# A change to a kernel

A Trainium2 kernel in raw Bass for eight cores. Each change is traced through the code before it is run; then its result is given, and at the end why.

## The inputs

From the reference program:

~~~python
D_MODEL = 2048
BATCH = 4
SEQ = 2048
DEPTH = 1
DEC_BATCH = 128
DEC_SEQ = 4
PAST_LEN = 16384
PAGE_SIZE = 128
CHUNK = 128
HEAD_DIM_A = 128
D_A = D_MODEL
H_A = D_A // HEAD_DIM_A
D_B = D_MODEL
K_CONV = 31
D_FF = 5632
EPS = 1e-6
SPLITS = (D_A, 2 * D_A, 2 * D_A + D_B, 2 * D_A + 2 * D_B, 2 * D_A + 2 * D_B + D_MODEL)
D_IN = 2 * D_A + 2 * D_B + 2 * D_MODEL
kernel_name = "hybrid_gmlp_conformer_conv_decode_step"
def setup_inputs(seed: int = 0) -> dict:
    key = jax.random.key(seed)
    ks = jax.random.split(key, 24)
    f32 = jnp.float32
    def nrm(k, shape, scale):
        return jax.random.normal(k, shape, f32) * scale
    def gain(k, shape):
        return 1.0 + 0.02 * jax.random.normal(k, shape, f32)
    L = DEPTH
    return {
        "x_prompt": nrm(ks[0], (BATCH, SEQ, D_MODEL), 1.0),
        "x_sample": nrm(ks[1], (DEC_BATCH, DEC_SEQ, D_MODEL), 1.0),
        "cache_conv": nrm(ks[2], (L, DEC_BATCH, K_CONV - 1, D_B), 0.5),
        "ffn1_norm": gain(ks[3], (L, D_MODEL)),
        "ffn1_w_gu": nrm(ks[4], (L, D_MODEL, 2 * D_FF), D_MODEL ** -0.5),
        "ffn1_w_down": nrm(ks[5], (L, D_FF, D_MODEL), D_FF ** -0.5),
        "mix_norm": gain(ks[6], (L, D_MODEL)),
        "w_in": nrm(ks[7], (L, D_MODEL, D_IN), D_MODEL ** -0.5),
        "w_s": nrm(ks[8], (L, H_A, CHUNK, CHUNK), CHUNK ** -0.5),
        "b_s": gain(ks[9], (L, H_A, CHUNK)),
        "ln_v_g": gain(ks[10], (L, D_A)),
        "ln_v_b": nrm(ks[11], (L, D_A), 0.02),
        "w_pa": nrm(ks[12], (L, D_A, D_MODEL), D_A ** -0.5),
        "w_dw": nrm(ks[13], (L, K_CONV, D_B), K_CONV ** -0.5),
        "b_dw": nrm(ks[14], (L, D_B), 0.02),
        "ln_c_g": gain(ks[15], (L, D_B)),
        "ln_c_b": nrm(ks[16], (L, D_B), 0.02),
        "w_pb": nrm(ks[17], (L, D_B, D_MODEL), D_B ** -0.5),
        "w_out": nrm(ks[18], (L, D_MODEL, D_MODEL), D_MODEL ** -0.5),
        "ffn2_norm": gain(ks[19], (L, D_MODEL)),
        "ffn2_w_gu": nrm(ks[20], (L, D_MODEL, 2 * D_FF), D_MODEL ** -0.5),
        "ffn2_w_down": nrm(ks[21], (L, D_FF, D_MODEL), D_FF ** -0.5),
        "final_norm": gain(ks[22], (D_MODEL,)),
    }
~~~

## The kernel

This version passes the check below. Parts that the changes do not touch are left out, as marked.

~~~python
import numpy as np
import concourse.bass as bass
import concourse.mybir as mybir
from concourse.bass_utils import run_bass_kernel_spmd
F32 = mybir.dt.float32
BF16 = mybir.dt.bfloat16
AF = mybir.ActivationFunctionType
ALU = mybir.AluOpType
D = 2048
KC = 16
DFF = 5632
NT = 1118
NB = 1088
EPS = 1e-6
ENGS = ["pe", "act", "dve", "pool", "sp"]
SEG_A = [(0, 364), (364, 364), (728, 390)]
SEG_B = [(0, 364), (364, 364), (728, 360)]
XOFF = [0, 23296, 46592]
PV_F1, PV_MIX, PV_F2, PV_FIN, PV_LCG, PV_LCB, PV_LVG, PV_LVB = range(8)
PV_BDW = 8 * 16
NPV = 8 * 16 + 64
NSLOT = 4
SLOT_B = 8192
SKEW = 3
OFF_PV = 0
OFF_ONES = OFF_PV + NPV * 4
OFF_EPS = OFF_ONES + 256
OFF_WST = OFF_EPS + 16
OFF_MS = OFF_WST + 4096
OFF_MSKC = OFF_MS + 2048
OFF_VST = OFF_MSKC + 128
OFF_MV = OFF_VST + 1728
OFF_RS = OFF_MV + 80
OFF_NM = OFF_RS + 48
OFF_SLOTS = 9280
assert OFF_NM + 48 <= OFF_SLOTS
OFF_A = OFF_SLOTS + NSLOT * SLOT_B
OFF_V = OFF_A
OFF_US = OFF_A + 36864
OFF_B = OFF_A + 71680
OFF_T = OFF_B + 71552
T_BYTES = 27520
ARENA_B = OFF_T + T_BYTES
class Plan:
    def __init__(self):
        self.q = {e: [] for e in ENGS}
        self.n = {e: 0 for e in ENGS}
        self.waited = {e: {} for e in ENGS}
        self.dcnt = {}
        self.needed = {e: set() for e in ENGS}
    def wait(self, eng, ev):
        if ev is None:
            return
        k, v = ev
        if self.waited[eng].get(k, 0) >= v:
            return
        self.waited[eng][k] = v
        if k in self.needed:
            self.needed[k].add(v)
        self.q[eng].append(("wait", k, v))
    def op(self, eng, fn, deps=()):
        for d in deps:
            self.wait(eng, d)
        self.n[eng] += 1
        self.q[eng].append(("op", fn, self.n[eng]))
        return (eng, self.n[eng])
    def dma(self, eng, out, in_, semkey, deps=()):
        for d in deps:
            self.wait(eng, d)
        c = self.dcnt.get(semkey, 0) + 16
        self.dcnt[semkey] = c
        self.q[eng].append(("dma", out, in_, semkey))
        return (semkey, c)
    def last(self, eng):
        return (eng, self.n[eng]) if self.n[eng] > 0 else None
class Ring:
    def __init__(self, items):
        self.items = items
        self.i = 0
        self.free = [[] for _ in items]
    def get(self):
        idx = self.i % len(self.items)
        self.i += 1
        return idx, self.items[idx], list(self.free[idx])
    def release(self, idx, events):
        self.free[idx] = [e for e in events if e is not None]
def build_program():
    nc = bass.Bass("TRN2", target_bir_lowering=False)
    def din(name, shape):
        return nc.dram_tensor(name, shape, F32, kind="ExternalInput").ap()
    def dout(name, shape):
        return nc.dram_tensor(name, shape, F32, kind="ExternalOutput").ap()
    xin = [din("xin%d" % s, [128, KC, SEG_A[s][1]]) for s in range(3)]
    cache = din("cache", [16, 30, D])
    cachep = din("cachep", [128, KC, 4, 128])
    pv_d = din("pv", [128, NPV])
    mskc_d = din("mskc", [128, 32])
    wp_d = din("wp", [128, KC, 144])
    maskt_d = din("maskt", [128, 128])
    masks_d = din("masks", [94, 64])
    wst_d = din("wst", [128, 16, 128])
    wcol_d = din("wcol", [94, 16, 4])
    bsr_d = din("bsr", [1, D])
    lnvg_d = din("lnvg", [1, D])
    lnvb_d = din("lnvb", [1, D])
    w_gu1 = din("w_gu1", [44, 128, 4096])
    w_dn1 = din("w_dn1", [32, 128, 2816])
    w_v = din("w_v", [8, 128, 4096])
    w_u = din("w_u", [8, 128, 4096])
# ... lines 110 to 112 left out
    w_out = din("w_out", [8, 128, 4096])
    w_gu2 = din("w_gu2", [44, 128, 4096])
    w_dn2 = din("w_dn2", [32, 128, 2816])
    y_o = dout("y", [128, KC, NB])
    vlast_o = dout("vlast", [128, D])
    vsamp_o = dout("vsamp", [64, D])
    cst_o = dout("cst", [128, KC, 94])
    csso_o = dout("csso", [16, 26, D])
    xsp = [nc.dram_tensor("xsp%d" % s, [128, KC, SEG_A[s][1]], F32, kind="Internal").ap() for s in range(3)]
    gd = nc.dram_tensor("gd", [KC, 128, 4, 280], BF16, kind="Internal").ap()
    cd = nc.dram_tensor("cd", [KC, 128, 4, 272], BF16, kind="Internal").ap()
    P = Plan()
    with nc.sbuf_tensor("arena", [128, ARENA_B // 4], F32) as arena, \
            nc.psum_tensor("ps", [128, 8, 512], F32) as ps:
        def view(off, shape, dt=F32):
            esz = 4 if dt == F32 else 2
            n = int(np.prod(shape))
            a = arena[:, off // 4:(off + n * esz) // 4]
            if dt != F32:
                a = a.bitcast(dt)
            if len(shape) == 2:
                a = a.rearrange("p (a b) -> p a b", a=shape[0])
            elif len(shape) == 3:
                a = a.rearrange("p (a b c) -> p a b c", a=shape[0], b=shape[1])
            return a
        PV = view(OFF_PV, [NPV])
        ONES = view(OFF_ONES, [128], BF16)
        EPSV = view(OFF_EPS, [4])
        WST = view(OFF_WST, [16, 128], BF16)
        MS = view(OFF_MS, [16, 64], BF16)
        MSKC = view(OFF_MSKC, [32])
        VST = view(OFF_VST, [9, 48])
        MV = view(OFF_MV, [9, 2])
        RS = view(OFF_RS, [9])
        NM = view(OFF_NM, [9])
        slots = [view(OFF_SLOTS + i * SLOT_B, [4096], BF16) for i in range(NSLOT)]
        X1 = [view(OFF_A + XOFF[s], [KC, SEG_A[s][1]]) for s in range(3)]
        X2 = [view(OFF_B + XOFF[s], [KC, SEG_B[s][1]]) for s in range(3)]
        H = view(OFF_B, [KC, NT], BF16)
        HID1 = view(OFF_B + 35776, [11, NT], BF16)
        CN = view(OFF_B + 35776, [KC, NB], BF16)
        H2 = view(OFF_US, [KC, NB], BF16)
        HID2 = view(OFF_A, [11, NB], BF16)
        V = view(OFF_V, [9, D], BF16)
        MM_ = view(OFF_V, [KC, NB], BF16)
        US = view(OFF_US, [KC, NB], BF16)
        RSTD = view(OFF_T, [1120])
        SQR = Ring([view(OFF_T + 4480 + i * 784, [392], BF16) for i in range(4)])
        TMPS = Ring([view(OFF_T + 7616 + i * 1568, [392]) for i in range(3)])
        banks = Ring([ps[:, b, :] for b in range(6)])
        stat_banks = Ring([ps[:, b, :] for b in (6, 7)])
        wring = Ring(slots)
        def mm(out, lhsT, rhs, start, stop, deps=()):
            return P.op("pe", lambda e: e.matmul(out, lhsT, rhs, start=start, stop=stop), deps)
        def act(out, in_, func, deps=(), **kw):
            return P.op("act", lambda e: e.activation(out=out, in_=in_, func=func, **kw), deps)
        def tt(out, in0, in1, op, deps=()):
            return P.op("dve", lambda e: e.tensor_tensor(out=out, in0=in0, in1=in1, op=op), deps)
        def ts(out, in0, s1, s2, op0, op1, deps=()):
            return P.op("dve", lambda e: e.tensor_scalar(out=out, in0=in0, scalar1=s1, scalar2=s2,
                                                         op0=op0, op1=op1), deps)
        def stt(out, in0, scalar, in1, op0, op1, deps=()):
            return P.op("dve", lambda e: e.scalar_tensor_tensor(out=out, in0=in0, scalar=scalar, in1=in1,
                                                                op0=op0, op1=op1), deps)
        def recip(out, in_, deps=()):
            return P.op("dve", lambda e: e.reciprocal(out=out, in_=in_), deps)
        def memset(out, val, deps=()):
            return P.op("dve", lambda e: e.memset(out, val), deps)
        def pvc(g, k):
            return PV[:, g * 16 + k:g * 16 + k + 1]
        def wload(src, n, after=()):
            idx, slot, free = wring.get()
            ev = P.dma("pool", slot[:, 0:n], src, "w%d" % idx, deps=free + list(after))
            return idx, slot, ev
        def wk(slot):
            return slot[:, 0:4096].rearrange("p (k n) -> p k n", n=256)
        e_ones = memset(ONES, 1.0)
        e_eps = memset(EPSV, EPS)
        e_mv = memset(MV, 1.0)
        x_ev = {}
        def load_tokens(s):
            for g in range(4):
                x_ev[(s, g)] = P.dma("sp", X1[s][:, 4 * g:4 * g + 4, :], xin[s][:, 4 * g:4 * g + 4, :],
                                     "x%d_%d" % (s, g))
        load_tokens(0)
        ev_pv = P.dma("sp", PV, pv_d, "c_pv")
        load_tokens(1)
        load_tokens(2)
        def rms_steps(gidx, Xs, Hout, segs, s, xdep, out):
            x0, n = segs[s]
            st = {}
            def square(k):
                si, sq, sfree = SQR.get()
                ea = act(sq[:, 0:n], Xs[s][:, k, 0:n], AF.Square, deps=[xdep(s, k)] + sfree)
                st[k] = (si, sq, ea)
            def step(k):
                def run():
                    if k == 0:
                        bi, bk, bfree = stat_banks.get()
                        st["bank"] = (bi, bk)
                        for q in range(3):
                            square(q)
                    else:
                        bfree = []
                    if k + 3 < KC:
                        square(k + 3)
                    si, sq, ea = st[k]
                    bi, bk = st["bank"]
                    lm = mm(bk[:, 0:n], ONES, sq[:, 0:n], k == 0, k == KC - 1, deps=[ea, e_ones] + bfree)
                    SQR.release(si, [lm])
                    st["mm"] = lm
                return run
            def finish():
                bi, bk = st["bank"]
                ea = act(RSTD[:, x0:x0 + n], bk[:, 0:n], AF.Sqrt, deps=[st["mm"], e_eps], bias=EPSV[:, 0:1],
                         scale=1.0 / D)
                stat_banks.release(bi, [ea])
                er = recip(RSTD[:, x0:x0 + n], RSTD[:, x0:x0 + n], deps=[ea])
                for k in range(KC):
                    o = Hout[:, k, x0:x0 + n] if Hout is not None else Xs[s][:, k, 0:n]
                    out[(s, k)] = stt(o, Xs[s][:, k, 0:n], pvc(gidx, k), RSTD[:, x0:x0 + n], ALU.mult, ALU.mult,
                                      deps=[er, ev_pv])
            return [step(k) for k in range(KC)] + [finish]
        def run_steps(steps, n):
            for _ in range(min(n, len(steps))):
                steps.pop(0)()
        def ffn(w_gu, w_dn, segs, Hv, HID, Xs, hready, seg_steps, tail_steps, dn_seg, x_final, hook):
            hid = {}
            hid_free = {0: None, 1: None, 2: None}
            def unit(slot, lev, jj, s, steps):
                x0, n = segs[s]
                W = wk(slot)
                gi_, bg, gfree = banks.get()
                ui_, bu, ufree = banks.get()
                lg = lu = None
                for k in range(KC):
                    lg = mm(bg[:, 0:n], W[:, k, 0:128], Hv[:, k, x0:x0 + n], k == 0, k == KC - 1,
                            deps=[lev, hready[(s, k)]] + (gfree if k == 0 else []))
                ti, tmp, tfree = TMPS.get()
                ea = act(tmp[:, 0:n], bg[:, 0:n], AF.Silu, deps=[lg] + tfree)
                banks.release(gi_, [ea])
                run_steps(steps, 3)
                for k in range(KC):
                    lu = mm(bu[:, 0:n], W[:, k, 128:256], Hv[:, k, x0:x0 + n], k == 0, k == KC - 1,
                            deps=(ufree if k == 0 else []))
                ed = tt(HID[:, jj, x0:x0 + n], tmp[:, 0:n], bu[:, 0:n], ALU.mult, deps=[ea, lu, hid_free[s]])
                banks.release(ui_, [ed])
                TMPS.release(ti, [ed])
                hid[s] = ed
                run_steps(steps, 3)
                return lu
            def down(W, m, mi, s, lev):
                x0, n = segs[s]
                bi, bk, bfree = banks.get()
                ld = None
                for jj in range(11):
                    ld = mm(bk[:, 0:n], W[:, jj, mi * 128:(mi + 1) * 128], HID[:, jj, x0:x0 + n], jj == 0, jj == 10,
                            deps=[lev, hid[s]] + (bfree if jj == 0 else []))
                ed = stt(Xs[s][:, m, 0:n], bk[:, 0:n], 0.5, Xs[s][:, m, 0:n], ALU.mult, ALU.add, deps=[ld])
                banks.release(bi, [ed])
                hid_free[s] = ld
                return ld, ed
            for gi in range(4):
                if gi == 0:
                    held = []
                    for jj in range(SKEW):
                        held.append(wload(w_gu[jj], 4096, after=hook("w", jj)))
                    for s in range(3):
                        for jj in range(SKEW):
                            wi, slot, lev = held[jj]
                            lu = unit(slot, lev, jj, s, seg_steps.get(s + 1, []) if s < 2 else [])
                            if s == 2:
                                wring.release(wi, [lu])
                        if s < 2:
                            run_steps(seg_steps.get(s + 1, []), 99)
                for jj in range(SKEW if gi == 0 else 0, 11):
                    wi, slot, lev = wload(w_gu[gi * 11 + jj], 4096)
                    lu = None
                    for s in range(3):
                        lu = unit(slot, lev, jj, s, [])
                    wring.release(wi, [lu])
                nm = 8 if gi < 3 else 8 - dn_seg
                for mp in range(nm):
                    wi, slot, lev = wload(w_dn[gi * 8 + mp], 2816)
                    W = slot[:, 0:2816].rearrange("p (j n) -> p j n", n=256)
                    ld = None
                    for mi in range(2):
                        for s in range(3):
                            ld, ed = down(W, mp * 2 + mi, mi, s, lev)
                            if gi == 3:
                                x_final[(s, mp * 2 + mi)] = ed
                    wring.release(wi, [ld])
                hook("g", gi)
                if gi == 3:
                    held = []
                    for mp in range(nm, 8):
                        held.append((mp,) + wload(w_dn[gi * 8 + mp], 2816))
                    for s in range(3):
                        for (mp, wi, slot, lev) in held:
                            W = slot[:, 0:2816].rearrange("p (j n) -> p j n", n=256)
                            for mi in range(2):
                                ld, ed = down(W, mp * 2 + mi, mi, s, lev)
                                x_final[(s, mp * 2 + mi)] = ed
                                if s > 0:
                                    run_steps(tail_steps[s - 1], 3)
                            if s == 2:
                                wring.release(wi, [ld])
                        if s > 0:
                            run_steps(tail_steps[s - 1], 99)
                        hook("s", s)
        h1 = {}
        steps1 = {s: rms_steps(PV_F1, X1, H, SEG_A, s, lambda s_, k: x_ev[(s_, k // 4)], h1) for s in range(3)}
        x1f = {}
        hm = {}
        stepsm = {s: rms_steps(PV_MIX, X1, H, SEG_A, s, lambda s_, k: x1f[(s_, k)], hm) for s in range(3)}
        sp_ev = {}
        DN_SEG = 3
        cst = {}
        def hook1(what, i):
            if what == "w":
                return [] if i == 0 else [x_ev[(i - 1, 3)]]
            if what == "g" and i == 0:
                o = OFF_T + 12320
                WSTT = view(o, [16, 128])
                MT = view(o + 8192, [128])
                MSK = view(o + 8704, [64])
                WCOL = view(o + 8960, [16, 4])
                g_ev = P.last("pe")
                c_ev = None
                for dst, src in ((MSKC, mskc_d), (MT, maskt_d), (MSK[0:94], masks_d), (WCOL[0:94], wcol_d),
                                 (WSTT, wst_d)):
                    c_ev = P.dma("sp", dst, src, "c1", deps=[g_ev])
                cst["ev"] = c_ev
                cst["v"] = (WSTT, MT, MSK, WCOL)
                P.dma("sp", csso_o, cache[:, 4:30, :], "o_csso")
            if what == "g" and i == 1:
                WSTT, MT, MSK, WCOL = cst["v"]
                tt(WST, WSTT, MT.unsqueeze(1).to_broadcast([128, 16, 128]), ALU.mult, deps=[cst["ev"]])
                cst["done"] = tt(MS[0:94].rearrange("p h (i s) -> p h i s", s=16),
                                 WCOL[0:94].unsqueeze(3).to_broadcast([94, 16, 4, 16]),
                                 MSK[0:94].rearrange("p (i s) -> p i s", s=16).unsqueeze(1)
                                 .to_broadcast([94, 16, 4, 16]), ALU.mult)
            if what == "g" and i == 3:
                m1 = 16 - 2 * DN_SEG
                for s in range(3):
                    sp_ev[(s, 0)] = P.dma("sp", xsp[s][:, 0:m1, :], X1[s][:, 0:m1, :], "xsa%d" % s,
                                          deps=[x1f[(s, m1 - 1)]])
            if what == "s":
                m1 = 16 - 2 * DN_SEG
                sp_ev[(i, 1)] = P.dma("sp", xsp[i][:, m1:16, :], X1[i][:, m1:16, :], "xsb%d" % i,
                                      deps=[x1f[(i, 15)]])
            return []
        run_steps(steps1[0], 99)
        ffn(w_gu1, w_dn1, SEG_A, H, HID1, X1, h1, {1: steps1[1], 2: steps1[2]}, stepsm, DN_SEG, x1f, hook1)
        o = OFF_US
        WD = []
        for _i in range(2):
            WD.append(view(o, [4, 9, 128], BF16)); o += 9216
        CNPR = Ring([view(o + i * 2176, [4, 272], BF16) for i in range(2)]); o += 4352
        WPR = Ring([view(o + i * 576, [144]) for i in range(3)]); o += 1728
        GS = [view(o + i * 1024, [4, 8, 16], BF16) for i in range(3)]; o += 3072
        GPB = [view(o + i * 2240, [4, 280], BF16) for i in range(2)]; o += 4480
        assert o <= OFF_US + 34816
        TSR = Ring([view(OFF_T + 7616 + i * 1568, [392]) for i in range(3)])
        GP = [view(OFF_T + 12320 + i * 2240, [4, 280], BF16) for i in range(3)]
        GTF = [view(OFF_T + 19040 + i * 376, [94]) for i in range(2)]
        e_gpz = None
        for i in range(3):
            e_gpz = memset(GP[i][:, 0:2, 0:1], 0.0, deps=[cst["done"]])
        gp_free = [[], [], []]
        gtf_free = [[], []]
        gpb_free = [[], []]
        gs_free = [[], [], []]
        wd_free = [[], []]
        gl = {}
        sh = {}
        x1_dead = []
        def glu_unit(c, slot, lev, s, steps):
            x0, n = SEG_A[s]
            W = wk(slot)
            bbi, bb, bbfree = banks.get()
            ai, ba, afree = banks.get()
            lb = la = None
            for k in range(KC):
                lb = mm(bb[:, 0:n], W[:, k, 128:256], H[:, k, x0:x0 + n], k == 0, k == KC - 1,
                        deps=[lev, hm[(s, k)]] + (bbfree if k == 0 else []))
            ti, tsg, tfree = TSR.get()
            ea = act(tsg[:, 0:n], bb[:, 0:n], AF.Sigmoid, deps=[lb] + tfree)
            banks.release(bbi, [ea])
            run_steps(steps, 3)
            for k in range(KC):
                la = mm(ba[:, 0:n], W[:, k, 0:128], H[:, k, x0:x0 + n], k == 0, k == KC - 1,
                        deps=(afree if k == 0 else []))
            G = GP[c % 3]
            np_ = n if s < 2 else 296
            q0 = 8 + x0 // 4
            eg = tt(G[:, :, q0:q0 + np_ // 4].rearrange("p r q -> p q r"),
                    tsg[:, 0:np_].rearrange("p (q r) -> p q r", r=4),
                    ba[:, 0:np_].rearrange("p (q r) -> p q r", r=4), ALU.mult, deps=[ea, la] + gp_free[c % 3])
            if s == 2:
                tt(G[:, :, 264:280], tsg[:, 296:360].rearrange("p (r s) -> p r s", s=16),
                   ba[:, 296:360].rearrange("p (r s) -> p r s", s=16), ALU.mult)
                tt(G[:, 2:4, 0:1], tsg[:, 360:362].rearrange("p (r s) -> p r s", s=1),
                   ba[:, 360:362].rearrange("p (r s) -> p r s", s=1), ALU.mult)
                tt(G[:, :, 1:8].rearrange("p r q -> p q r"), tsg[:, 362:390].rearrange("p (q r) -> p q r", r=4),
                   ba[:, 362:390].rearrange("p (q r) -> p q r", r=4), ALU.mult)
                eg = tt(GTF[c % 2], tsg[:, 266:360], ba[:, 266:360], ALU.mult, deps=gtf_free[c % 2])
                gl[c] = eg
            banks.release(ai, [eg])
            TSR.release(ti, [eg])
            run_steps(steps, 3)
            return la
        def glu_out(c):
            ev = P.dma("sp", gd[c], GP[c % 3], "gw%d" % (c % 3), deps=[gl[c]])
            gp_free[c % 3] = [ev]
            od = P.dma("sp", cst_o[:, c, :], GTF[c % 2], "o_cst%d" % (c % 2))
            gtf_free[c % 2] = [od]
            r = None
            for j in range(4):
                r = P.dma("sp", GPB[c % 2][32 * j:32 * j + 32], gd[c].rearrange("(g c) j n -> j c g n", g=4)[j],
                          "gr%d" % (c % 2), deps=[ev] + gpb_free[c % 2] + x1_dead)
            sh[c] = r
        def conv_weights(c):
            wi, wp, wfree = WPR.get()
            wev = P.dma("sp", wp, wp_d[:, c, :], "wp%d" % wi, deps=wfree + x1_dead)
            e = None
            for h in range(2):
                e = tt(WD[c % 2][:, 2 * h:2 * h + 2].rearrange("p g b (i c) -> p (g b i) c", c=32),
                       MSKC.unsqueeze(1).to_broadcast([128, 72, 32]),
                       wp[:, 72 * h:72 * h + 72].unsqueeze(2).to_broadcast([128, 72, 32]), ALU.mult,
                       deps=[wev] + wd_free[c % 2] + x1_dead)
            WPR.release(wi, [e])
            gsev = P.dma("pool", GS[c % 3], cachep[:, c].rearrange("p g (q s) -> p g q s", s=16), "gs%d" % (c % 3),
                         deps=gs_free[c % 3] + x1_dead)
            return e, gsev
        cw = {}
        cn_ev = {}
        def conv(c):
            e_w, e_gs = cw[c]
            ci, cnp, cfree = CNPR.get()
            ev = ls = None
            Wd, G, S = WD[c % 2], GPB[c % 2], GS[c % 3]
            for g in range(4):
                bi, bk, bfree = banks.get()
                for b in range(9):
                    mm(bk[:, 0:256], Wd[:, g, b, :], G[:, g, b:b + 256], b == 0, b == 8,
                       deps=[e_w, sh[c]] + (bfree if b == 0 else []))
                for b in range(9):
                    rhs = S[:, g, b, :] if b < 8 else G[:, g, 264:280]
                    ls = mm(bk[:, 256:272], Wd[:, g, b, :], rhs, b == 0, b == 8, deps=[e_gs])
                ev = act(cnp[:, g, :], bk[:, 0:272], AF.Identity, deps=[ls] + cfree,
                         bias=PV[:, PV_BDW + 4 * c + g:PV_BDW + 4 * c + g + 1], scale=1.0)
                banks.release(bi, [ev])
            wd_free[c % 2] = [ls]
            gpb_free[c % 2] = [ls]
            gs_free[c % 3] = [ls]
            wv = P.dma("sp", cd[c], cnp, "cw%d" % ci, deps=[ev])
            CNPR.release(ci, [wv])
            r = None
            for g in range(4):
                r = P.dma("sp", CN[32 * g:32 * g + 32, c].rearrange("p (i n) -> p i n", n=272),
                          cd[c].rearrange("(i c) g n -> g c i n", i=4)[g], "cr%d" % (c % 4), deps=[wv])
            cn_ev[c] = r
        held = [wload(w_glu[c], 4096) for c in range(SKEW)]
        for s in range(3):
            for c in range(SKEW):
                wi, slot, lev = held[c]
                la = glu_unit(c, slot, lev, s, stepsm[2])
                if s == 2:
                    wring.release(wi, [la])
                    if c == 0:
                        x1_dead = [hm[(0, 15)], hm[(1, 15)], hm[(2, 15)]] + list(sp_ev.values())
                    cw[c] = conv_weights(c) if c < 2 else None
                    if c < 2:
                        glu_out(c)
            if s == 0:
                run_steps(stepsm[2], 99)
        conv(0)
        cw[2] = conv_weights(2)
        glu_out(2)
        conv(1)
        for c in range(SKEW, KC):
            wi, slot, lev = wload(w_glu[c], 4096)
            cw[c] = conv_weights(c)
            la = None
            for s in range(3):
                la = glu_unit(c, slot, lev, s, [])
            wring.release(wi, [la])
            glu_out(c)
            conv(c - 1)
        conv(KC - 1)
        MEAN = view(OFF_T, [NB])
        RSC = view(OFF_T + 4352, [NB])
        SQC = Ring([view(OFF_T + 8704 + i * 768, [384], BF16) for i in range(6)])
        TBR = Ring([view(OFF_US + i * 4352, [NB]) for i in range(8)])
        TBR.free = [[wd_free[0][0], wd_free[1][0]] + [cn_ev[c] for c in range(KC)] for _ in range(8)]
        BSB = view(OFF_T + 19328, [D])
        bs_ev = P.dma("sp", BSB, bsr_d.to_broadcast([128, D]), "bs", deps=gp_free[0] + gp_free[1] + gp_free[2]
                      + gtf_free[0] + gtf_free[1])
        def rowsum(q):
            def run():
                rbi, rbk, rbfree = banks.get()
                erw = mm(rbk[:, 0:512], ONES, WST[:, 4 * q:4 * q + 4, :].rearrange("p a b -> p (a b)"), True, True,
                         deps=rbfree + [cst["done"]])
                for hh in range(4):
                    h = 4 * q + hh
                    e = stt(BSB[:, h * 128:(h + 1) * 128], rbk[:, hh * 128:(hh + 1) * 128], pvc(PV_LVB, h),
                            BSB[:, h * 128:(h + 1) * 128], ALU.mult, ALU.add, deps=[erw, bs_ev])
                banks.release(rbi, [e])
            return run
        t_dead = [gl[KC - 1], hm[(2, 15)]]
        lnst = {}
        def ln_square(s, k):
            x0, n = SEG_B[s]
            si, sq, sfree = SQC.get()
            ea = act(sq[:, 0:n], CN[:, k, x0:x0 + n], AF.Square, deps=[cn_ev[k]] + t_dead + sfree)
            lnst[(s, k)] = (si, sq, ea)
        def ln_step(s, k):
            def run():
                x0, n = SEG_B[s]
                f1 = f2 = []
                if k == 0:
                    b1, s1, f1 = stat_banks.get()
                    b2, s2, f2 = stat_banks.get()
                    lnst[s] = (b1, s1, b2, s2)
                    for q in range(3):
                        ln_square(s, q)
                if k + 3 < KC:
                    ln_square(s, k + 3)
                b1, s1, b2, s2 = lnst[s]
                si, sq, ea = lnst[(s, k)]
                mm(s1[:, 0:n], ONES, CN[:, k, x0:x0 + n], k == 0, k == KC - 1, deps=[cn_ev[k]] + f1)
                lq = mm(s2[:, 0:n], ONES, sq[:, 0:n], k == 0, k == KC - 1, deps=[ea] + f2)
                SQC.release(si, [lq])
                if k == KC - 1:
                    m_, r_ = MEAN[:, x0:x0 + n], RSC[:, x0:x0 + n]
                    e1 = ts(m_, s1[:, 0:n], 1.0 / D, 0.0, ALU.mult, ALU.add, deps=[lq])
                    stat_banks.release(b1, [e1])
                    e2 = stt(r_, m_, -1.0, m_, ALU.mult, ALU.mult, deps=[e1])
                    e3 = stt(r_, s2[:, 0:n], 1.0 / D, r_, ALU.mult, ALU.add, deps=[e2])
                    stat_banks.release(b2, [e3])
                    lnst["e3"] = e3
            return run
        def ln_root():
            e4 = act(RSC, RSC, AF.Sqrt, deps=[lnst["e3"], e_eps], bias=EPSV[:, 0:1], scale=1.0)
            lnst["e5"] = recip(RSC, RSC, deps=[e4])
        def nothing():
            pass
        pend = []
        cn_fin = {}
        def ln_apply(k):
            def run():
                ti, tb, tfree = TBR.get()
                e6 = tt(tb, CN[:, k, :], MEAN, ALU.subtract, deps=[lnst["e5"]] + tfree)
                e7 = tt(tb, tb, RSC, ALU.mult, deps=[e6])
                pend.append((k, ti, tb, e7))
            return run
        def ln_silu(ks):
            def run():
                for (kk, tj, tbb, e) in [p_ for p_ in pend if p_[0] in ks]:
                    act(CN[:, kk, 0:1024].rearrange("p (q r) -> p r q", r=4),
                        tbb.rearrange("p (r n) -> p r n", n=272)[:, :, 0:256], AF.Silu, deps=[e],
                        scale=pvc(PV_LCG, kk), bias=pvc(PV_LCB, kk))
                    e9 = act(CN[:, kk, 1024:1088].rearrange("p (r s) -> p r s", s=16),
                             tbb.rearrange("p (r n) -> p r n", n=272)[:, :, 256:272], AF.Silu, deps=[e],
                             scale=pvc(PV_LCG, kk), bias=pvc(PV_LCB, kk))
                    TBR.release(tj, [e9])
                    cn_fin[kk] = e9
            return run
# ... lines 582 to 589 left out
        vt = [(t, 128, t * 128) for t in range(8)] + [(8, 94, 1024)]
        v_wait = x1_dead
        st_ev = {}
        v_stats = []
        def v_stat(t, rows, nb, eg):
            e = P.op("dve", lambda e, t=t, rows=rows, nb=nb: e.bn_stats(
                out=VST[0:rows, t, nb * 6:nb * 6 + 6], in_=V[0:rows, t, nb * 256:(nb + 1) * 256]), deps=[eg])
            if nb == 7:
                st_ev[t] = P.op("dve", lambda e, t=t, rows=rows: e.bn_aggr(out=MV[0:rows, t, :],
                                                                           in_=VST[0:rows, t, :]),
                                deps=[e, e_mv])
        for nb in range(8):
            wi, slot, lev = wload(w_v[nb], 4096)
            W = wk(slot)
# ... lines 604 to 629 left out
        VT = [view(OFF_US + 6272 + i * 8192, [D]) for i in range(2)]
        LNG = view(OFF_US + 6272 + 16384, [D])
        LNB = [view(OFF_US + 6272 + 24576, [992]), view(OFF_T + 12800, [1056])]
# ... lines 633 to 642 left out
        def v_out(vtile, rows, out, e_in, key):
            e1 = tt(vtile[0:rows], vtile[0:rows], LNG[0:rows], ALU.mult, deps=[e_in, ln_ev])
            tt(vtile[0:rows, 0:992], vtile[0:rows, 0:992], LNB[0][0:rows], ALU.add, deps=[e1])
            e2 = tt(vtile[0:rows, 992:2048], vtile[0:rows, 992:2048], LNB[1][0:rows], ALU.add, deps=[e1])
            return P.dma("sp", out, vtile[0:rows], key, deps=[e2])
# ... lines 648 to 654 left out
        us_after = []
        def u_unit(c, W, ci, s, lev):
            x0, n = SEG_B[s]
            bi, bk, bfree = banks.get()
            lm = None
            for k in range(KC):
                lm = mm(bk[:, 0:n], W[:, k, ci * 128:(ci + 1) * 128], H[:, k, x0:x0 + n], k == 0, k == KC - 1,
                        deps=[lev] + (bfree if k == 0 else []))
            u_ev[c] = act(U32[c % 2][:, x0:x0 + n], bk[:, 0:n], AF.Gelu_apprx_tanh, deps=[lm] + u_free[c % 2])
            banks.release(bi, [u_ev[c]])
            return lm
# ... lines 666 to 693 left out
        for cp_ in range(8):
            wi, slot, lev = wload(w_u[cp_], 4096)
            W = wk(slot)
# ... lines 697 to 710 left out
        SAR = Ring([view(OFF_T + i * 1472, [364]) for i in range(2)])
        SBR = Ring([view(OFF_T + 2944 + i * 1472, [364]) for i in range(2)])
        TAR = Ring([(view(OFF_T + 5888 + i * 2944, [364]), view(OFF_T + 7360 + i * 2944, [364])) for i in range(2)])
# ... lines 714 to 716 left out
        for c in range(KC):
# ... lines 718 to 721 left out
            for s in range(3):
# ... lines 723 to 751 left out
                m_ev = tt(MM_[:, c, x0:x0 + n], ta[:, 0:n], tb[:, 0:n], ALU.add, deps=[e1, e2])
            wring.release(w2i, [lgb])
            wring.release(w1i, [lya])
        rl = {}
        for mg in range(4):
            for s in range(3):
                rl[(s, mg)] = P.dma("sp", X2[s][:, 4 * mg:4 * mg + 4, :],
                                    xsp[s][:, 4 * mg:4 * mg + 4, 0:SEG_B[s][1]], "xr%d_%d" % (s, mg),
                                    deps=[lya, lyb, lgb, sp_ev[(s, 0)], sp_ev[(s, 1)]])
        x2f = {}
        h2 = {}
        steps2 = {s: rms_steps(PV_F2, X2, H2, SEG_B, s, lambda s_, k: x2f[(s_, k)], h2) for s in range(3)}
        def out_unit(W, mi, m, s, lev):
            x0, n = SEG_B[s]
            bi, bk, bfree = banks.get()
            lm = None
            for k in range(KC):
                lm = mm(bk[:, 0:n], W[:, k, mi * 128:(mi + 1) * 128], MM_[:, k, x0:x0 + n], k == 0, k == KC - 1,
                        deps=[lev, m_ev] + (bfree if k == 0 else []))
            x2f[(s, m)] = tt(X2[s][:, m, :], bk[:, 0:n], X2[s][:, m, :], ALU.add, deps=[lm, rl[(s, m // 4)]])
            banks.release(bi, [x2f[(s, m)]])
            return lm
        OUT_SEG = 3
        for mp in range(8 - OUT_SEG):
            wi, slot, lev = wload(w_out[mp], 4096)
            lm = None
            for mi in range(2):
                for s in range(3):
                    lm = out_unit(wk(slot), mi, mp * 2 + mi, s, lev)
            wring.release(wi, [lm])
        held = [(mp,) + wload(w_out[mp], 4096) for mp in range(8 - OUT_SEG, 8)]
        for s in range(3):
            for (mp, wi, slot, lev) in held:
                for mi in range(2):
                    lm = out_unit(wk(slot), mi, mp * 2 + mi, s, lev)
                    if s > 0:
                        run_steps(steps2[s - 1], 3)
                if s == 2:
                    wring.release(wi, [lm])
            if s > 0:
                run_steps(steps2[s - 1], 99)
        x3f = {}
        yf = {}
        stepsf = {s: rms_steps(PV_FIN, X2, None, SEG_B, s, lambda s_, k: x3f[(s_, k)], yf) for s in range(3)}
        def hook2(what, i):
            return []
        ffn(w_gu2, w_dn2, SEG_B, H2, HID2, X2, h2, {1: steps2[2]}, stepsf, 3, x3f, hook2)
        run_steps(stepsf[2], 99)
        for s in range(3):
            x0, n = SEG_B[s]
            for g in range(4):
                P.dma("sp", y_o[:, 4 * g:4 * g + 4, x0:x0 + n], X2[s][:, 4 * g:4 * g + 4, :], "o_y",
                      deps=[yf[(s, 4 * g + 3)]])
        for ok_ in sorted(k for k in P.dcnt if k.startswith("o_")):
            P.wait("sp", (ok_, P.dcnt[ok_]))
        dkeys = sorted(P.dcnt.keys())
        import contextlib
        with contextlib.ExitStack() as stack:
            esem = {e: stack.enter_context(nc.semaphore("s_" + e)) for e in ("pe", "act", "dve", "pool")}
            dsem = {k: stack.enter_context(nc.semaphore("d_" + k)) for k in dkeys}
            block = stack.enter_context(nc.Block())
            sigval = {}
            for e in ("pe", "act", "dve", "pool"):
                need = sorted(P.needed[e])
                sigval[e] = {idx: i + 1 for i, idx in enumerate(need)}
            def emit(eng, e):
                for item in P.q[eng]:
                    if item[0] == "wait":
                        k, v = item[1], item[2]
                        if k in esem:
                            e.wait_ge(esem[k], sigval[k][v])
                        else:
                            e.wait_ge(dsem[k], v)
                    elif item[0] == "op":
                        ins = item[1](e)
                        idx = item[2]
                        if eng in sigval and idx in sigval[eng]:
                            ins.then_inc(esem[eng], 1)
                    else:
                        ins = e.dma_start(out=item[1], in_=item[2])
                        ins.then_inc(dsem[item[3]], 16)
            @block.tensor
            def _(e):
                emit("pe", e)
            @block.scalar
            def _(e):
                emit("act", e)
            @block.vector
            def _(e):
                emit("dve", e)
            @block.gpsimd
            def _(e):
                emit("pool", e)
            @block.sync
            def _(e):
                emit("sp", e)
    return nc
_CACHE = {}
def _consts():
    jj = np.arange(128)
    maskt = (jj[:, None] <= jj[None, :]).astype(np.float32)
    p = np.arange(64)
    pj, ps_ = p // 16, p % 16
    masks = np.zeros((94, 64), np.float32)
    masks[0:64] = ((ps_[:, None] == ps_[None, :]) & (pj[:, None] <= pj[None, :])).astype(np.float32)
    mskc = np.tile(np.eye(32, dtype=np.float32), (4, 1))
    return maskt, masks, mskc
def _pack_cols(ws, tiles):
    out = np.empty((len(tiles), 128, 4096), np.float32)
    for t, ranges in enumerate(tiles):
        blk = np.concatenate([ws[a][:, c0:c0 + n] for (a, c0, n) in ranges], axis=1)
        out[t] = blk.reshape(16, 128, 256).transpose(1, 0, 2).reshape(128, 4096)
    return out
def _pack_down(w):
    out = np.empty((32, 128, 2816), np.float32)
    for g in range(4):
        for mp in range(8):
            blk = w[g * 1408:(g + 1) * 1408, mp * 256:(mp + 1) * 256]
            out[g * 8 + mp] = blk.reshape(11, 128, 256).transpose(1, 0, 2).reshape(128, 2816)
    return out
def _pack_taps(wd):
    wp = np.zeros((4, 32, KC, 4, 9, 4), np.float32)
    w = wd.reshape(31, KC, 4, 32)
    for j in range(4):
        for b in range(9):
            for i in range(4):
                k = 4 * b + j - i - 2
                if 0 <= k <= 30:
                    wp[j, :, :, :, b, i] = w[k].transpose(2, 0, 1)
    return wp.reshape(128, KC, 144)
def _pack_cache(cc):
    out = np.zeros((4, 32, KC, 4, 8, 16), np.float32)
    c = cc.reshape(16, 30, KC, 4, 32)
    for j in range(4):
        for q in range(8):
            rr = 4 * q + j - 2
            if rr >= 0:
                out[j, :, :, :, q, :] = c[:, rr].transpose(3, 1, 2, 0)
    return out.reshape(128, KC, 4, 128)
def kernel(x_prompt, x_sample, cache_conv, ffn1_norm, ffn1_w_gu, ffn1_w_down, mix_norm,
# ... lines 892 to 894 left out
    A = lambda a: np.ascontiguousarray(np.asarray(a, dtype=f32))
# ... lines 896 to 904 left out
    pv[:, PV_BDW:] = np.tile(A(b_dw[0]).reshape(64, 32).T, (4, 1))
# ... lines 906 to 912 left out
        "wp": _pack_taps(A(w_dw[0])),
# ... lines 914 to 937 left out
        cc = cache_conv[0, c * 16:(c + 1) * 16]
# ... lines 939 to 942 left out
    R = res.results
# ... lines 944 to 964 left out
~~~

## The check

Each version is built for the chip and then run in the instruction-level simulator with its race detector on. The run must end, and the outputs must be finite and agree with the reference within bounds. A version can fail by a data race, a semaphore race, a deadlock, NaN or inf, wrong values, a read of memory that it has not written, or a refusal by the build. The simulator fills memory that was never written with NaN and refuses most reads of bytes that still belong to an earlier tile.

## Change 1, to the kernel above

~~~diff
--- before.py
+++ after.py
@@ -28,7 +28,7 @@
 OFF_WST = OFF_EPS + 16
 OFF_MS = OFF_WST + 4096
 OFF_MSKC = OFF_MS + 2048
-OFF_VST = OFF_MSKC + 128
+OFF_VST = OFF_MSKC + 64
 OFF_MV = OFF_VST + 1728
 OFF_RS = OFF_MV + 80
 OFF_NM = OFF_RS + 48
@@ -140,7 +140,8 @@
         EPSV = view(OFF_EPS, [4])
         WST = view(OFF_WST, [16, 128], BF16)
         MS = view(OFF_MS, [16, 64], BF16)
-        MSKC = view(OFF_MSKC, [32])
+        MSKC = view(OFF_MSKC, [32], BF16)
+        WP = view(OFF_T + 19840, [KC, 144], BF16)
         VST = view(OFF_VST, [9, 48])
         MV = view(OFF_MV, [9, 2])
         RS = view(OFF_RS, [9])
@@ -190,14 +191,12 @@
         e_eps = memset(EPSV, EPS)
         e_mv = memset(MV, 1.0)
         x_ev = {}
-        def load_tokens(s):
+        def load_tokens(s, after=()):
             for g in range(4):
                 x_ev[(s, g)] = P.dma("sp", X1[s][:, 4 * g:4 * g + 4, :], xin[s][:, 4 * g:4 * g + 4, :],
-                                     "x%d_%d" % (s, g))
+                                     "x%d_%d" % (s, g), deps=after)
         load_tokens(0)
         ev_pv = P.dma("sp", PV, pv_d, "c_pv")
-        load_tokens(1)
-        load_tokens(2)
         def rms_steps(gidx, Xs, Hout, segs, s, xdep, out):
             x0, n = segs[s]
             st = {}
@@ -236,7 +235,7 @@
         def run_steps(steps, n):
             for _ in range(min(n, len(steps))):
                 steps.pop(0)()
-        def ffn(w_gu, w_dn, segs, Hv, HID, Xs, hready, seg_steps, tail_steps, dn_seg, x_final, hook):
+        def ffn(w_gu, w_dn, segs, Hv, HID, Xs, hready, seg_steps, tail_steps, dn_seg, x_final, hook, first_order):
             hid = {}
             hid_free = {0: None, 1: None, 2: None}
             def unit(slot, lev, jj, s, steps):
@@ -277,14 +276,17 @@
                     held = []
                     for jj in range(SKEW):
                         held.append(wload(w_gu[jj], 4096, after=hook("w", jj)))
-                    for s in range(3):
-                        for jj in range(SKEW):
-                            wi, slot, lev = held[jj]
-                            lu = unit(slot, lev, jj, s, seg_steps.get(s + 1, []) if s < 2 else [])
-                            if s == 2:
-                                wring.release(wi, [lu])
-                        if s < 2:
-                            run_steps(seg_steps.get(s + 1, []), 99)
+                        hook("wl", jj, held[jj][2])
+                    for (s, jj) in first_order:
+                        wi, slot, lev = held[jj]
+                        if (s, jj) == (1, 0):
+                            run_steps(seg_steps.get(1, []), 99)
+                        if (s, jj) == (2, 0):
+                            run_steps(seg_steps.get(2, []), 99)
+                        nxt = 1 if (s, jj) in first_order[:first_order.index((1, 0))] else 2
+                        lu = unit(slot, lev, jj, s, seg_steps.get(nxt, []) if s < 2 else [])
+                        if s == 2:
+                            wring.release(wi, [lu])
                 for jj in range(SKEW if gi == 0 else 0, 11):
                     wi, slot, lev = wload(w_gu[gi * 11 + jj], 4096)
                     lu = None
@@ -328,9 +330,11 @@
         sp_ev = {}
         DN_SEG = 3
         cst = {}
-        def hook1(what, i):
+        def hook1(what, i, ev=None):
             if what == "w":
                 return [] if i == 0 else [x_ev[(i - 1, 3)]]
+            if what == "wl" and i < 2:
+                load_tokens(i + 1, [ev])
             if what == "g" and i == 0:
                 o = OFF_T + 12320
                 WSTT = view(o, [16, 128])
@@ -339,7 +343,7 @@
                 WCOL = view(o + 8960, [16, 4])
                 g_ev = P.last("pe")
                 c_ev = None
-                for dst, src in ((MSKC, mskc_d), (MT, maskt_d), (MSK[0:94], masks_d), (WCOL[0:94], wcol_d),
+                for dst, src in ((MT, maskt_d), (MSK[0:94], masks_d), (WCOL[0:94], wcol_d),
                                  (WSTT, wst_d)):
                     c_ev = P.dma("sp", dst, src, "c1", deps=[g_ev])
                 cst["ev"] = c_ev
@@ -352,6 +356,9 @@
                                  WCOL[0:94].unsqueeze(3).to_broadcast([94, 16, 4, 16]),
                                  MSK[0:94].rearrange("p (i s) -> p i s", s=16).unsqueeze(1)
                                  .to_broadcast([94, 16, 4, 16]), ALU.mult)
+            if what == "g" and i == 2:
+                P.dma("pool", MSKC, mskc_d, "c_wp", deps=[cst["done"]])
+                cst["wp"] = P.dma("pool", WP, wp_d, "c_wp")
             if what == "g" and i == 3:
                 m1 = 16 - 2 * DN_SEG
                 for s in range(3):
@@ -363,15 +370,15 @@
                                       deps=[x1f[(i, 15)]])
             return []
         run_steps(steps1[0], 99)
-        ffn(w_gu1, w_dn1, SEG_A, H, HID1, X1, h1, {1: steps1[1], 2: steps1[2]}, stepsm, DN_SEG, x1f, hook1)
+        ffn(w_gu1, w_dn1, SEG_A, H, HID1, X1, h1, {1: steps1[1], 2: steps1[2]}, stepsm, DN_SEG, x1f, hook1,
+            [(0, 0), (0, 1), (1, 0), (1, 1), (0, 2), (1, 2), (2, 0), (2, 1), (2, 2)])
         o = OFF_US
         WD = []
         for _i in range(2):
             WD.append(view(o, [4, 9, 128], BF16)); o += 9216
         CNPR = Ring([view(o + i * 2176, [4, 272], BF16) for i in range(2)]); o += 4352
-        WPR = Ring([view(o + i * 576, [144]) for i in range(3)]); o += 1728
         GS = [view(o + i * 1024, [4, 8, 16], BF16) for i in range(3)]; o += 3072
-        GPB = [view(o + i * 2240, [4, 280], BF16) for i in range(2)]; o += 4480
+        GPB = [view(o + i * 2240, [4, 280], BF16) for i in range(3)]; o += 6720
         assert o <= OFF_US + 34816
         TSR = Ring([view(OFF_T + 7616 + i * 1568, [392]) for i in range(3)])
         GP = [view(OFF_T + 12320 + i * 2240, [4, 280], BF16) for i in range(3)]
@@ -381,7 +388,7 @@
             e_gpz = memset(GP[i][:, 0:2, 0:1], 0.0, deps=[cst["done"]])
         gp_free = [[], [], []]
         gtf_free = [[], []]
-        gpb_free = [[], []]
+        gpb_free = [[], [], []]
         gs_free = [[], [], []]
         wd_free = [[], []]
         gl = {}
@@ -429,29 +436,29 @@
             gtf_free[c % 2] = [od]
             r = None
             for j in range(4):
-                r = P.dma("sp", GPB[c % 2][32 * j:32 * j + 32], gd[c].rearrange("(g c) j n -> j c g n", g=4)[j],
-                          "gr%d" % (c % 2), deps=[ev] + gpb_free[c % 2] + x1_dead)
+                r = P.dma("sp", GPB[c % 3][32 * j:32 * j + 32], gd[c].rearrange("(g c) j n -> j c g n", g=4)[j],
+                          "gr%d" % (c % 3), deps=[ev] + gpb_free[c % 3] + x1_dead)
             sh[c] = r
         def conv_weights(c):
-            wi, wp, wfree = WPR.get()
-            wev = P.dma("sp", wp, wp_d[:, c, :], "wp%d" % wi, deps=wfree + x1_dead)
+            wp = WP[:, c]
             e = None
             for h in range(2):
                 e = tt(WD[c % 2][:, 2 * h:2 * h + 2].rearrange("p g b (i c) -> p (g b i) c", c=32),
                        MSKC.unsqueeze(1).to_broadcast([128, 72, 32]),
                        wp[:, 72 * h:72 * h + 72].unsqueeze(2).to_broadcast([128, 72, 32]), ALU.mult,
-                       deps=[wev] + wd_free[c % 2] + x1_dead)
-            WPR.release(wi, [e])
-            gsev = P.dma("pool", GS[c % 3], cachep[:, c].rearrange("p g (q s) -> p g q s", s=16), "gs%d" % (c % 3),
+                       deps=[cst["wp"]] + wd_free[c % 2] + x1_dead)
+            return e
+        def conv_cache(c):
+            return P.dma("pool", GS[c % 3], cachep[:, c].rearrange("p g (q s) -> p g q s", s=16), "gs%d" % (c % 3),
                          deps=gs_free[c % 3] + x1_dead)
-            return e, gsev
+        cg = {}
         cw = {}
         cn_ev = {}
         def conv(c):
-            e_w, e_gs = cw[c]
+            e_w, e_gs = cw[c], cg[c]
             ci, cnp, cfree = CNPR.get()
             ev = ls = None
-            Wd, G, S = WD[c % 2], GPB[c % 2], GS[c % 3]
+            Wd, G, S = WD[c % 2], GPB[c % 3], GS[c % 3]
             for g in range(4):
                 bi, bk, bfree = banks.get()
                 for b in range(9):
@@ -464,7 +471,7 @@
                          bias=PV[:, PV_BDW + 4 * c + g:PV_BDW + 4 * c + g + 1], scale=1.0)
                 banks.release(bi, [ev])
             wd_free[c % 2] = [ls]
-            gpb_free[c % 2] = [ls]
+            gpb_free[c % 3] = [ls]
             gs_free[c % 3] = [ls]
             wv = P.dma("sp", cd[c], cnp, "cw%d" % ci, deps=[ev])
             CNPR.release(ci, [wv])
@@ -482,24 +489,27 @@
                     wring.release(wi, [la])
                     if c == 0:
                         x1_dead = [hm[(0, 15)], hm[(1, 15)], hm[(2, 15)]] + list(sp_ev.values())
-                    cw[c] = conv_weights(c) if c < 2 else None
-                    if c < 2:
-                        glu_out(c)
+                    glu_out(c)
             if s == 0:
                 run_steps(stepsm[2], 99)
-        conv(0)
-        cw[2] = conv_weights(2)
-        glu_out(2)
-        conv(1)
+        for c in range(3):
+            cg[c] = conv_cache(c)
+        cw[0] = conv_weights(0)
+        cw[1] = conv_weights(1)
+        order = {3: [0], 4: [1, 2], 5: [3, 4]}
         for c in range(SKEW, KC):
             wi, slot, lev = wload(w_glu[c], 4096)
-            cw[c] = conv_weights(c)
             la = None
             for s in range(3):
                 la = glu_unit(c, slot, lev, s, [])
             wring.release(wi, [la])
             glu_out(c)
-            conv(c - 1)
+            for cc in order.get(c, [c - 1]):
+                conv(cc)
+                if cc + 2 < KC:
+                    cw[cc + 2] = conv_weights(cc + 2)
+                if cc + 3 < KC:
+                    cg[cc + 3] = conv_cache(cc + 3)
         conv(KC - 1)
         MEAN = view(OFF_T, [NB])
         RSC = view(OFF_T + 4352, [NB])
@@ -508,7 +518,7 @@
         TBR.free = [[wd_free[0][0], wd_free[1][0]] + [cn_ev[c] for c in range(KC)] for _ in range(8)]
         BSB = view(OFF_T + 19328, [D])
         bs_ev = P.dma("sp", BSB, bsr_d.to_broadcast([128, D]), "bs", deps=gp_free[0] + gp_free[1] + gp_free[2]
-                      + gtf_free[0] + gtf_free[1])
+                      + gtf_free[0] + gtf_free[1] + [cw[KC - 1]])
         def rowsum(q):
             def run():
                 rbi, rbk, rbfree = banks.get()
@@ -793,9 +803,10 @@
         x3f = {}
         yf = {}
         stepsf = {s: rms_steps(PV_FIN, X2, None, SEG_B, s, lambda s_, k: x3f[(s_, k)], yf) for s in range(3)}
-        def hook2(what, i):
+        def hook2(what, i, ev=None):
             return []
-        ffn(w_gu2, w_dn2, SEG_B, H2, HID2, X2, h2, {1: steps2[2]}, stepsf, 3, x3f, hook2)
+        ffn(w_gu2, w_dn2, SEG_B, H2, HID2, X2, h2, {1: steps2[2]}, stepsf, 3, x3f, hook2,
+            [(s, jj) for s in range(3) for jj in range(SKEW)])
         run_steps(stepsf[2], 99)
         for s in range(3):
             x0, n = SEG_B[s]
~~~

### Trace

1. The hunks, in diff order.
 - `OFF_VST` moves down 64 bytes. `MSKC` becomes BF16. A new `WP` [16,144] BF16 sits at `OFF_T + 19840`.
 - `load_tokens` gains `after`. The calls for segments 1 and 2 move into `hook1("wl", ...)`.
 - `ffn` takes `first_order` and iterates over it for the three held weights.
 - In `hook1`, MSKC leaves the `c1` group, and MSKC and WP load on pool under `c_wp` at group 2.
 - `WPR` goes. `GPB` grows from 2 to 3 buffers, with `gpb_free` and `gr0..gr2` to match.
 - `conv_weights` reads `WP`. `conv_cache` is split out into `cg`.
 - The GLU/conv schedule is rewritten: `glu_out` for c = 0, 1, 2 comes early, followed by `order = {3: [0], 4: [1, 2], 5: [3, 4]}`.
 - `bs_ev` gains `cw[KC - 1]`. `hook2` and the second `ffn` call are adapted.

2. Constants. PV takes 0-768, ONES ends at 1024, EPS at 1040, WST at 5136 and MS at 7184. MSKC takes 7184-7248, which is 32 × 2 bytes. VST ends at 8976, MV at 9056, RS at 9104 and NM is placed there, so `OFF_NM + 48` = 9152 ≤ 9280. All starts are multiples of 4. This closes.

3. Does WP hit a live tenant of the T region? WP occupies 19840 to 19840 + 4608 = 24448. GTF ends at 19040 + 752 = 19792 and GP ends at 19040, so both lie below it. WSTT (12320-20512), MT (20512-21024), MSK (to 21280) and WCOL (to 21536) do overlap. Their last readers are the two `tt` calls of group 1, and the pool DMA has `deps=[cst["done"]]`, the later of the two. BSB (19328-27520) overlaps later, but `bs_ev` now waits for `cw[KC - 1]`, the last DVE reader of WP. `cw[15]` is made at cc = 13, so the name exists. Ordered on both sides.

4. Are the two `c_wp` DMAs legal and fully awaited? Both convert F32 to BF16 and are issued from pool. The Trainium skill's DMA page, "DMA: Bandwidth & Descriptors", ties casting to GpSimd issue. `cst["wp"]` is (`c_wp`, 32), the full total of both, so it covers MSKC as well as WP. The DVE product then has two BF16 SBUF inputs and a BF16 output, all starting at partition 0. Legal.

5. Startup order: can it cycle? `wload(w_gu[0])` has no wait. `hook("wl", 0, ...)` queues `load_tokens(1)` on sp behind w0 = 16. `hook("w", 1)` returns `x_ev[(0, 3)]`, already queued. "wl" 1 queues segment 2 behind w1. `hook("w", 2)` returns `x_ev[(1, 3)]`, which was created at "wl" 0. The chain w0 → x1 → w2 and x0 → w1 → x2 has no cycle, and each key exists when it is looked up.

6. `first_order` in FFN1: (0,0), (0,1), then (1,0), which first drains `steps1[1]`. Units (1,0), (1,1), (0,2) and (1,2) feed `steps1[2]`, and (2,0) drains it. So `hready[(1, k)]` and `hready[(2, k)]` exist before use. Slots are released only at s == 2, which comes last for every jj. In FFN2 the list is the plain nest: `seg_steps[1]` = `steps2[2]` is fed during s = 0 and drained at (1,0). No change of meaning there.

7. Space under OFF_US: WD 18432, CNPR to 22784, GS to 25856, three GPB to 32576 ≤ 34816. The later TBR cover waits for both `wd_free` entries and every `cn_ev`. Those are PE and DMA events after the final reads of GPB and GS. Closes.

8. Weights and cache under the new schedule. `cw[0]` and `cw[1]` come before the loop, and conv(cc) then makes `cw[cc+2]` and `cg[cc+3]`. WD[cc % 2] is rewritten behind `wd_free[cc % 2]`, just set by conv(cc). GS is rewritten behind `gs_free[cc % 3]`, also just set. Trip 4: conv(1), `cw[3]`, `cg[4]`, conv(2) with `cw[2]` from trip 3, then `cw[4]`. Trip 5: conv(3), conv(4). Every key exists, and no wait targets an event queued behind itself.

9. GPB is written in `glu_out(c)`, not after a conv. Is conv(c-3) traced before `glu_out(c)` in every trip? The write is `GPB[c % 3]` with `deps=[ev] + gpb_free[c % 3] + x1_dead`. The loop body runs `glu_out(c)` first and `for cc in order.get(c, [c - 1]): conv(cc)` after it.
 - Before the loop: `glu_out(0)`, `(1)`, `(2)` fill GPB[0], [1], [2] and bring gr0, gr1, gr2 to 64 each. No conv has run, so `gpb_free` = [[], [], []].
 - Trip 3: `glu_out(3)` writes GPB[0] with `gpb_free[0] == []`. conv(0), the reader of the first contents, is traced only afterwards.
 - Trip 4: `glu_out(4)` writes GPB[1] with `gpb_free[1] == []`. conv(1) follows it.
 - Trip 5: `glu_out(5)` writes GPB[2] after conv(2) of trip 4. Ordered.
 - Trip 6: GPB[0] after conv(3) of trip 5. Ordered. A middle trip 10 writes GPB[1] behind conv(7), and trip 15 writes GPB[0] behind conv(12). Both ordered.

10. Could another wait on sp order trip 3 after conv(0)? sp waits for `gl[3]` (a DVE product of glu_unit(3)), for gw0 = 32, and for `x1_dead`, already seen. glu_unit(3) on PE stands before the conv(0) matmuls, so neither event implies that conv(0) has read anything. Earlier sp entries for c = 0, 1, 2 wait on gw and `gl`, never on gr. Queue position gives nothing either: conv(0) runs on PE, and nothing queued on sp before these DMAs waits for it.

11. Consequence. The four trip-3 DMAs write GPB[0] while conv(0) on PE, released by gr0 ≥ 64 and `cw[0]`, reads `G[:, g, b:b + 256]` from the same bytes over four groups. Write against read is unordered. Trip 4 repeats this on GPB[1] against conv(1).

12. Secondary effect on semaphores: gr0 rises toward 128 with no wait on gr0 by sp between; could PE's wait for 64 be met by a mix of c = 0 and c = 3 increments? In time, the c = 0 transfers have a whole glu_unit(3) to land, and the trip-3 DMAs must first wait for the gd write. The overlapping memory access starts before the trip-3 increments, which come at completion. Wrong conv values for c = 0 may follow too, but they rank after the detector.

13. The left-out lines of the w_v and w_u phases and of the branch loop lie after this point and do not bear on it.

14. Weighing. Startup, WP placement, `c_wp` totals, WD and GS reuse and BSB all close. The GPB reuse at c = 3 and c = 4 lacks any order with conv(0) and conv(1), on every schedule. The forecast is a data race on GPB[0].

Verdict before the run: it fails with a data race (chance of passing: 3 in 100).

### Result

The version failed with a data race.

~~~text
RaceCondition: Single-core race (core 0)
WRITE(arena) without proper synchronization with prior op READ(arena) which is PE instruction #6817, but this WRITE is only synchronized with PE instructions through #6816. The current op is SDMA packets on HWDGE queue of SP (qSPDynamicHW) engines 0,1,2,3,4,5,6,7,8,9,10,11,12,13,14,15 (#44 on engine 0).
Prior Instruction I-7585 :  PE Matmult out=[dt.float32@ps_set:[[4096, 128], [1, 256]]] in=[dt.bfloat16@arena_set+52384:[[106400, 128], [1, 256]], dt.bfloat16@arena_set+39456:[[106400, 128], [1, 128]]] start_tensor_calc=True stop_tensor_calc=False tile_size=(128, 128) tile_position=(0, 0) 
Current Instruction I-29427 :  SP DMACopy out=[dt.bfloat16@arena_set+52384:[[106400, 32], [280, 4], [1, 280]]] in=[dt.bfloat16@gd_set+430080:[[1120, 32], [35840, 4], [1, 280]]] queue=qSPDynamicHW mode=Copy oob_is_err=True cce_op=AluOpType.bypass single_packet=False ant_dge_precooked=True  update:S[d_gr0]+=16
~~~

## Trying a fix

Steps 9 to 11 found this. I-29427 adds to `d_gr0` from `gd_set+430080`, c = 3, and writes `arena_set+52384`, `GPB[0]`. I-7585 is conv(0)'s first matmul, PE #6817, while the write is ordered only through #6816. The repair must record conv(c - 3) before `glu_out(c)` takes `gpb_free`.

~~~diff
--- before.py
+++ after.py
@@ -504,5 +504,4 @@
                 la = glu_unit(c, slot, lev, s, [])
             wring.release(wi, [la])
-            glu_out(c)
             for cc in order.get(c, [c - 1]):
                 conv(cc)
@@ -511,4 +510,5 @@
                 if cc + 3 < KC:
                     cg[cc + 3] = conv_cache(cc + 3)
+            glu_out(c)
         conv(KC - 1)
         MEAN = view(OFF_T, [NB])
~~~

conv(0), conv(1) and conv(2) now fill `gpb_free` before `glu_out(3)`, `(4)` and `(5)` read it, so bytes and gr counts are both ordered. Every conv finds `sh` from an earlier trip, including conv(4) in trip 5; conv(15) follows the loop. Each wait still names an event traced earlier, so no cycle appears, and no space changes. A fault hidden in later code remains the main risk. Chance of passing: 90 in 100.

The patched version passed the check.

The pass confirms that recording the convs first closes the fault; the patched version was not run on a chip. The patch cures the fault but over-orders: from trip 5 on the old order held, and the `gd` and `cst_o` writes now also queue on SP behind conv(c - 1). By this reading, moving only the `gr` loop, which takes `gpb_free`, would do. The try's "Every conv finds `sh` from an earlier trip" is loose: `sh[0]` to `sh[2]` are made before the loop.

## Why change 1 failed

The deciding rule comes from the code and the message: an empty `gpb_free` entry adds no wait on the reader to the write's dependencies.

The passing kernel traced `conv(0)` before `glu_out(2)`, and later `conv(c - 1)` each trip, so each rewrite of one of its two buffers found `gpb_free` filled.

The Trainium skill's architecture page calls unsynced concurrent access a real hazard, so a chip could feed `conv(0)` the data of c = 3.

The trace in hindsight. Step 9 decided it, by running trips 3 and 4 and finding `gpb_free[0] == []`, then `gpb_free[1] == []`. Step 10 excluded other orderings, and the message agrees. Recounted: 4 × 16 = 64 on gr0; gw0 = 32; GPB ends at 32576; WP ends at 24448; the 48 bytes allotted to NM end at 9152; trips 10 and 15 wait for conv(7) and conv(12).

The patched version keeps the startup order, the WP placement, the `c_wp` pair and the third GPB buffer, so those closures stand in the simulator. Step 12's mix on gr0 was not reported. In the patched version the c = 3 increments come after conv(0) has waited for 64, so it cannot arise. The finding rested on no left-out line.

To carry over. When consumers are deferred while producers keep their place, run the first trips by hand. Check for each buffer that the reader's release is recorded before the next write to that buffer takes its dependency list, or that another wait orders that write after the reader.
